# A change to a kernel

A Trainium2 kernel in raw Bass. Each change is traced through the code before it is run; then its result is given, and at the end why.

## The inputs

From the reference program:

~~~python
D_MODEL = 1024
BATCH = 1
SEQ = 512
DEPTH = 1
HGRN_KDIM = 128
HGRN_VDIM = 128
HGRN_HEADS = D_MODEL // HGRN_KDIM
HGRN_WIDTH = HGRN_HEADS * HGRN_KDIM
GLA_CHUNK = 64
SG_CHUNK = 128
SG_GROUP_CH = 128
SG_GROUPS = D_MODEL // SG_GROUP_CH
SG_WIDTH = SG_GROUPS * SG_GROUP_CH
IN_SPLITS = (HGRN_WIDTH, HGRN_WIDTH, HGRN_WIDTH, HGRN_WIDTH, HGRN_WIDTH,
             SG_WIDTH, SG_WIDTH, SG_WIDTH, D_MODEL, D_MODEL)
IN_WIDTH = 5 * HGRN_WIDTH + 3 * SG_WIDTH + 2 * D_MODEL
RMS_EPS = 1e-6
LN_EPS = 1e-5
LB_FLOOR = 1e-20
DEPTH_2 = 2
GRID_W = 64
CTX_LEN = 256
N_MIXERS = 2
BLK = 128
WINDOW = 128
ROPE_BASE = 10000.0
EPS = 1e-6
NEG_INF = -1e30
A_HEADS = 16
A_KV_HEADS = 4
A_GROUP = A_HEADS // A_KV_HEADS
A_HEAD_DIM = 64
A_WIDTH = A_HEADS * A_HEAD_DIM
A_KV_WIDTH = A_KV_HEADS * A_HEAD_DIM
A_IN = A_WIDTH + 2 * A_KV_WIDTH + A_WIDTH
B_HEADS = 16
B_NOPE = 64
B_ROPE = 32
B_V = 64
B_Q_RANK = 256
B_KV_RANK = 128
B_WIDTH = B_HEADS * B_V
_drawn_inputs = setup_inputs
def setup_inputs(seed=0):
    out = dict(first_inputs(seed))
    for name, value in second_inputs(seed + 1).items():
        if name != "x":
            out[name + "_2"] = value
    return out
def setup_inputs(seed=0):
    import zlib
    import numpy as np
    out = dict(_drawn_inputs(seed))
    spreads = {}
    factors = {'gnorm_w': 3.68,
     'ln_w': 5.623,
     'ln_b': 8.0,
     'b_s': 3.073,
     'norm_g_0_2': 8.0,
     'ada_b_0_2': 3.962,
     'a_sinks_0_2': 8.0,
     'norm_g_1_2': 8.0,
     'ada_b_1_2': 5.299,
     'b_q_norm_1_2': 8.0,
     'b_kv_norm_1_2': 8.0}
    for name, (base, spread) in spreads.items():
        noise = np.random.default_rng([zlib.crc32(name.encode()), seed]).standard_normal(out[name].shape)
        drawn = base * np.exp(spread * noise) if base else spread * noise
        out[name] = __import__('jax').numpy.asarray(drawn.astype(out[name].dtype))
    for name, factor in factors.items():
        out[name] = (out[name] * factor).astype(out[name].dtype)
    return out
~~~

## The kernel

This version passes the check below. Parts that the changes do not touch are left out, as marked.

~~~python
import concourse.bass as bass
from concourse import mybir
from contextlib import ExitStack
F32 = mybir.dt.float32
F32R = mybir.dt.float32r
U8 = mybir.dt.uint8
ACT = mybir.ActivationFunctionType
ALU = mybir.AluOpType
AX = mybir.AxisListType
P = 128
D = 1024
KT = D // P
S = 512
NT = S // P
C = 256
# ... lines 16 to 18 left out
STRIP = 256
# ... lines 20 to 28 left out
A_HEADS, A_KV, A_HD, A_GROUP = 16, 4, 64, 4
B_HEADS, B_NOPE, B_ROPE, B_V, B_QR, B_KVR = 16, 64, 32, 64, 256, 128
B_QK = B_NOPE + B_ROPE
ALL = C + S
NC = C // P
# ... lines 34 to 37 left out
    def __init__(self, before, iters, strips, counted=True):
# ... lines 39 to 44 left out
        self.t0 = before.t0 + before.iters * before.per if before else 0
        assert len(strips) % 2 == 0 and len(self.split) % 2 == 0
        self.last = before.strips[-2:] if before else ()
    def n(self, it, s):
        return len(self.strips) * it + (self.n0 + s)
    def k(self, it, s):
        return len(self.split) * it + (self.k0 + sum(i < s for i in self.split))
    def t(self, it, s):
        return self.per * it + (self.t0 + 2 * sum(i < s for i in self.split) * (self.per > 0))
# ... lines 54 to 60 left out
def block_kernel(nc, t):
    ctx = ExitStack()
    with ctx:
        place = {"at": (nc.sbuf_base + 63) // 64 * 64}
        def at(name, shape, dtype, offset):
            return nc.alloc_sbuf_tensor_at(name, shape, dtype, offset=offset)
# ... lines 67 to 71 left out
        KB = 1024
        r_raw, r_w = region(16 * KB), region(32 * KB)
        r_h, r_ya, r_yb = region(32 * KB), region(32 * KB), region(32 * KB)
        raw = at("raw", [P, 2, 2048], F32, r_raw)
        w_hi = at("w_hi", [P, 2, 2048], F32R, r_w)
        w_lo = at("w_lo", [P, 2, 2048], F32R, r_w + 16 * KB)
# ... lines 78 to 115 left out
        ident = at("ident", [P, P], F32, region(512))
# ... lines 117 to 119 left out
        yc_hi = at("yc_hi", [P, KT, C], F32R, r_yb + 16 * KB)
        yc_lo = at("yc_lo", [P, KT, C], F32R, r_yb + 24 * KB)
        q_all = at("q_all", [P, KT, ALL], F32, r_ya)
# ... lines 123 to 131 left out
        q_sk = [at(f"q_sk{n}", [P, A_GROUP, ALL], F32R, r_h + 12 * KB * n) for n in range(2)]
        kh_sk = [at(f"kh_sk{n}", [P, ALL], F32R, r_yb + 6 * KB * n) for n in range(2)]
        kl_sk = [at(f"kl_sk{n}", [P, ALL], F32R, r_yb + 6 * KB * n + 3 * KB) for n in range(2)]
        PROB = C + 3 * BLK
        prob = [at(f"prob{n}", [P, PROB], F32, b + 4 * PROB * i) for n, (b, i) in enumerate(
            [(r_h + 24 * KB, 0), (r_h + 24 * KB, 1), (r_h + 24 * KB, 2), (r_w + 8 * KB, 0), (r_w + 8 * KB, 1),
             (r_w + 8 * KB, 2), (r_w + 24 * KB, 0), (r_w + 24 * KB, 1)])]
        pT = [at(f"pT{n}", [P, S], F32, r_tmp + 2 * KB * n) for n in range(4)]
        A_QUADS = A_KV * (NC + NT)
        m_neg = at("m_neg", [P, 4 * A_QUADS], F32, r_s + 16 * KB + 4 * PROB)
# ... lines 142 to 154 stand in the diff
        ckv_lo = at("ckv_lo", [P, ALL], F32R, r_ya + 11 * KB)
        cq = at("cq", [P, 2, S], F32, r_ya + 14 * KB)
        ckv = at("ckv", [P, ALL], F32, r_ya + 18 * KB)
        kr = at("kr", [P, ALL], F32, r_ya + 21 * KB)
        cos_b = at("cos_b", [P, S], F32, r_ya + 24 * KB)
        sin_b = at("sin_b", [P, S], F32, r_ya + 26 * KB)
        vb = at("vb", [P, NC + NT, D], F32, r_yb)
        probT_b = at("probT_b", [P, 2, ALL], F32, r_yb + 24 * KB)
        q_b = at("q_b", [P, 2, S], F32, r_h + 16 * KB)
        k_b = at("k_b", [P, 2, ALL], F32, r_h + 20 * KB)
        prob_b = at("prob_b", [P, 2, ALL], F32, r_h + 26 * KB)
        o_b = at("o_b", [P, NT, D], F32, r_h)
# ... lines 167 to 199 left out
        sink8 = at("sink8", [P, A_HEADS], F32, region(64))
        mods = at("mods", [P, 2, KT], F32, region(64))
        a_small = at("a_small", [P, 2, 8], F32, region(64))
        ps = ctx.enter_context(nc.psum_tensor("ps", [P, 8, S], F32))
        def sem(name):
            return ctx.enter_context(nc.semaphore(name))
        s_raw = [sem("s_raw0"), sem("s_raw1")]
        s_hi = sem("s_hi")
        s_lo = sem("s_lo")
        s_proj = sem("s_proj")
        s_ada = sem("s_ada")
        s_adaev = sem("s_adaev")
        s_free = sem("s_free")
# ... lines 213 to 269 left out
        s_nh = sem("s_nh")
        s_nhh = sem("s_nhh")
        s_nhl = sem("s_nhl")
# ... lines 273 to 277 left out
        s_akl = sem("s_akl")
        s_aqh = sem("s_aqh")
        s_aql = sem("s_aql")
        s_aqd = sem("s_aqd")
        s_asc = sem("s_asc")
        s_amax = sem("s_amax")
        s_aneg = sem("s_aneg")
        s_aexp = sem("s_aexp")
        s_atr = sem("s_atr")
        s_aph = sem("s_aph")
        s_apl = sem("s_apl")
        s_apv = sem("s_apv")
# ... lines 290 to 296 stand in the diff
        s_tr = sem("s_tr")
        s_cpa = sem("s_cpa")
        s_cpd = sem("s_cpd")
        s_pv = sem("s_pv")
        s_oo = sem("s_oo")
        s_ot = sem("s_ot")
        s_og = sem("s_og")
# ... lines 304 to 328 left out
        a_out = Phase(a_g, 2, ("o", "o"))
        b_in = Phase(a_out, 1, ("cq", "kv"))
# ... lines 331 to 337 left out
        BLOCKS = [[(g, b) for b in quad_blocks(i)] for g, i in QUADS]
        FIRST = [sum(len(b) for b in BLOCKS[:x]) for x in range(A_QUADS + 1)]
# ... lines 340 to 359 left out
        def k_of(a, slot, n=STRIP):
            return a[:, slot, 0:KT * n].rearrange("p (k n) -> p k n", k=KT)
        @block.sync
        def _(sp):
            sp.dma_start(x_tok[:, :, :], t["x"][0, :, :].rearrange("(n p) d -> p n d", p=P)).then_inc(s_x, 16)
            sp.dma_start(ident[:, :], t["ident"]).then_inc(s_const, 16)
# ... lines 366 to 371 left out
            def load(ph, it, s, src):
                n = ph.n(it, s)
                if s >= 2 or ph.last or not (isinstance(it, int) and it == 0):
# ... lines 375 to 379 left out
                    else:
                        sp.wait_ge(s_lo, ph.k(it, s) - splits + 1)
# ... lines 382 to 449 left out
            for g in range(1, A_KV):
                for half in range(2):
                    low, up_ = slice(half * A_HD, (half + 1) * A_HD), slice((1 - half) * A_HD, (2 - half) * A_HD)
# ... lines 453 to 476 left out
        def _(act):
            def hi(ph, it, s, used=None):
                act.wait_ge(s_raw[s % 2], 16 * ph.n(it, s) + 32 - 16 * (s % 2))
                done = ph.t(it, s) - 2
# ... lines 481 to 503 left out
            def head_tiles(it, first):
                sig = 13 * it
                for s, kind in enumerate(HEAD_STRIPS):
# ... lines 507 to 516 left out
                    for j in range(2):
# ... lines 518 to 521 left out
                        bank, a, b = ps[:, j, :], tmp[:, 2 * j, :], tmp[:, 2 * j + 1, :]
# ... lines 523 to 613 left out
            act.wait_ge(s_proj, outs.t0)
            for k in range(KT):
                act.wait_ge(s_m, k // 2 + 1)
                nc.scalar.activation(h_hi[:, k, :], merged[:, k, :], ACT.Copy).then_inc(s_mh, 1)
            act.wait_ge(s_yal, KT)
            for k in range(KT):
                act.wait_ge(s_xt, KT + k + 1)
                nc.scalar.activation(xT[:, k, :], ps[:, 2 + k % 4, :], ACT.Copy).then_inc(s_xe, 1)
# ... lines 622 to 624 left out
            for k in range(KT):
                act.wait_ge(s_ct, k + 1)
                nc.scalar.activation(xcT[:, k, :], ps[:, 6 + k % 2, 0:C], ACT.Copy).then_inc(s_ctx, 1)
            cnt = {"sq": 0, "n": 0, "h": 0}
            def pair(k):
                return tmp[:, 2 * (k % 2):2 * (k % 2) + 2, :].rearrange("p a s -> p (a s)")
            def norm(srcs, ready, n):
                for k, parts in enumerate(srcs):
                    if ready[k]:
                        act.wait_ge(*ready[k])
                    if k >= 2:
                        act.wait_ge(s_nmm, cnt["sq"] - 1)
# ... lines 637 to 645 left out
                act.wait_ge(s_nms, cnt["n"])
                nc.scalar.activation(pair(1)[:, 0:n], pair(0)[:, 0:n], ACT.Sqrt).then_inc(s_nrs, 1)
            def parts(hi_of):
                for k, (dst, src) in enumerate(hi_of):
                    cnt["h"] += 1
                    act.wait_ge(s_nh, cnt["h"])
                    nc.scalar.activation(dst, src, ACT.Copy).then_inc(s_nhh, 1)
# ... lines 653 to 657 left out
            act.wait_ge(s_nhl, KT)
# ... lines 659 to 661 left out
            act.wait_ge(s_nhl, 2 * KT)
            def order(phases):
                return [(ph, it, s) for ph in phases for it in range(ph.iters) for s in range(len(ph.split))]
            def gate_sig(ph, it, s, j, ctx_):
                act.wait_ge(s_proj, ph.t(it, s) + j + 1)
# ... lines 667 to 694 left out
            def turned(u, x, n, pT):
# ... lines 696 to 699 left out
                nc.scalar.activation(pT[:, x % 2, 0:w], ps[:, 4, 0:w], ACT.Copy).then_inc(s_cpa, 1)
            def a_stage(g, piece):
                if piece == 0:
                    if g >= 2:
                        act.wait_ge(s_asc, 4 * (NC + NT) * (g - 1))
                    nc.scalar.activation(kh_sk[g % 2][:, :], k_all[:, g, :], ACT.Copy).then_inc(s_akh, 1)
                else:
                    half = piece - 1
                    heads_of = q_sk[g % 2][:, :, :].rearrange("p (m h) s -> p m h s", h=2)
                    r = slice(half * A_HD, (half + 1) * A_HD)
                    nc.scalar.activation(heads_of[r, :, half, :], q_all[r, 2 * g:2 * g + 2, :], ACT.Copy).then_inc(s_aqh, 1)
            def a_exp(x, h):
                u, n = 4 * x + h, P * len(BLOCKS[x])
                act.wait_ge(s_aneg, 2 * x + h // 2 + 1)
                p = prob[u % 8][:, 0:n]
                nc.scalar.activation(p, p, ACT.Exp, bias=m_neg[:, u:u + 1], scale=float(A_HD) ** -0.5,
                                     accum_out=p_sum[:, u:u + 1]).then_inc(s_aexp, 1)
            def a_even(c):
                act.wait_ge(s_atr, c + 1)
# ... lines 719 to 724 stand in the diff
            for x in range(A_QUADS + 1):
                even = [c for c in range(FIRST[x - 1], FIRST[x]) if c % 2 == 0] if x else []
                for h in range(A_GROUP):
                    if h != 1 and even:
# ... lines 729 to 765 stand in the diff
                    hi(b_v, 0, 0)
                elif n:
                    hi(*seq[n + 1])
                for j in range(2):
                    gate_sig(ph, it, s, j, False)
            hi(b_v, 0, 1, (s_proj, b_v.t0))
            for m in range(2):
                hi(b_up, 0, m, (s_vb, (NC + NT) * (m + 1)))
            units = [(h, i) for h in range(B_HEADS) for i in range(NT)]
            for x in range(len(units) + 1):
# ... lines 776 to 778 left out
                if x < len(units):
                    h, i = units[x]
                    exps(u, x, prob_b, ps[:, 2 * (x % 2):2 * (x % 2) + 2, :].rearrange("p a s -> p (a s)")[:, 0:ALL],
                         B_QK ** -0.5, a_small)
                    if h % 2 == 0 and i == 0 and 2 <= h // 2 + 1 < B_HEADS // 2:
                        m = h // 2 + 1
                        hi(b_up, m // 2, m % 2, (s_upe, 6 * (m - 1)))
            hi(b_out, 0, 0, (s_upe, 6 * 7))
            hi(b_out, 0, 1, (s_upe, 6 * 8))
            for k in range(KT):
                cnt["h"] += 1
                act.wait_ge(s_nh, cnt["h"])
# ... lines 791 to 797 stand in the diff
                    x = 2 * n + h
                    act.wait_ge(s_ft, x + 1)
                    nc.scalar.activation(out_tok[:, n, h * S:(h + 1) * S], ps[:, 4 + x % 2, :], ACT.Copy).then_inc(s_fe, 1)
        @block.gpsimd
        def _(pool):
            def lo(ph, it, s):
                pool.wait_ge(s_hi, ph.k(it, s) + 1)
                nc.gpsimd.tensor_tensor(w_lo[:, ph.w(s), :], raw[:, s % 2, :], w_hi[:, ph.w(s), :].bitcast(F32),
                                        ALU.subtract).then_inc(s_lo, 1)
            nc.gpsimd.memset(ones[:, :], 1.0).then_inc(s_ones, 1)
            lo(heads, 0, 0)
            for k in range(KT):
                pool.wait_ge(s_hh, k + 1)
                nc.gpsimd.tensor_tensor(h_lo[:, k, :], tmp[:, k % 2, :], h_hi[:, k, :].bitcast(F32),
                                        ALU.subtract).then_inc(s_hl, 1)
# ... lines 813 to 819 left out
            for n in range(NT):
# ... lines 821 to 823 left out
                nc.gpsimd.tensor_tensor(vs[:, n, :], vs[:, n, :], ln_b_all[:, :], ALU.add).then_inc(s_vs, 1)
                if n == 1:
                    lo(gates, 0, 2)
            def split_y(g):
                pool.wait_ge(s_ybh, g + 1)
                nc.gpsimd.tensor_tensor(yb_lo[:, g, :], tmp[:, 3, :], yb_hi[:, g, :].bitcast(F32), ALU.subtract).then_inc(s_ybl, 1)
            for g in range(GCH):
# ... lines 831 to 836 left out
                if g >= 6:
                    for k in range(4 * (g - 6), 4 * (g - 6) + 4):
                        pool.wait_ge(s_yah, k + 1)
                        nc.gpsimd.tensor_tensor(ya_lo[:, k, :], y_a[:, k, :], ya_hi[:, k, :].bitcast(F32), ALU.subtract).then_inc(s_yal, 1)
# ... lines 841 to 845 left out
            for k in range(KT):
                pool.wait_ge(s_mh, k + 1)
                nc.gpsimd.tensor_tensor(h_lo[:, k, :], merged[:, k, :], h_hi[:, k, :].bitcast(F32), ALU.subtract).then_inc(s_ml, 1)
            for n in range(1, 4):
                lo(outs, n // 2, n % 2)
            cnt = {"h": 0}
            def low(parts):
                cnt["h"] += 1
                pool.wait_ge(s_nhh, cnt["h"])
                for dst, src, high in parts:
                    last = nc.gpsimd.tensor_tensor(dst, src, high.bitcast(F32), ALU.subtract)
                last.then_inc(s_nhl, 1)
            def pair(k):
                return tmp[:, 2 * (k % 2):2 * (k % 2) + 2, :].rearrange("p a s -> p (a s)")
# ... lines 860 to 864 left out
            for k in range(KT):
                low([(hc_lo[:, k, :], tmp[:, k % 2, 0:C], hc_hi[:, k, :])])
            lo(a_q, 0, 0)
            for k in range(KT):
                low([(h_lo[:, k, :], tmp[:, k % 2, :], h_hi[:, k, :])])
            lo(a_q, 0, 1)
            lo(a_q, 1, 0)
            lo(a_q, 1, 1)
            strips(a_kv, a_g)
            lo(a_out, 0, 0)
            def k_low(g):
# ... lines 876 to 900 stand in the diff
            lo(b_in, 0, 1)
            for k in range(KT):
                low([(h_lo[:, k, :], tmp[:, k % 2, :], h_hi[:, k, :])])
            for k in range(KT):
                low([(hc_lo[:, k, :], tmp[:, k % 2, 0:C], hc_hi[:, k, :])])
            lo(b_g, 0, 0)
            for k in range(2):
                low([(cq_lo[:, k, :], tmp[:, k, :], cq_hi[:, k, :])])
            lo(b_g, 0, 1)
            low([(ckv_lo[:, :], pair(0)[:, 0:ALL], ckv_hi[:, :])])
# ... lines 911 to 920 left out
        def _(dve):
            v = nc.vector
            chain = {"n": 0}
            def link(ins):
                chain["n"] = chain["n"] + 1
                ins.then_inc(s_dve, 1)
                dve.wait_ge(s_dve, chain["n"])
            dve.sem_inc(s_y, 1)
# ... lines 929 to 932 left out
            v.tensor_tensor(lb_raw[:, :, :], lbs, lbs, ALU.subtract).then_inc(s_lbx, 1)
# ... lines 934 to 941 left out
            v.reciprocal(tmp[:, 2, :], tmp[:, 3, :]).then_inc(s_ms, 1)
# ... lines 943 to 983 left out
            def gla_keep(g, l):
                bank = 2 + 2 * (l % 2)
                v.copy_predicated(a_diag[:, :, :, :].rearrange("p h n s -> p (h n) s"),
                                  masks[:, l - 1, :].unsqueeze(1).to_broadcast([P, 2 * NT, P]),
                                  ps[:, bank:bank + 2, :].rearrange("p a (n s) -> p (a n) s", s=P)).then_inc(s_gcp_dve, 1)
            def gla_norm(g):
                dve.wait_ge(s_gla, 12 * g + 12)
                v.tensor_scalar(kb[:, :, :], ps[:, 4:6, :], 1.0 / P, RMS_EPS, ALU.mult, ALU.add).then_inc(s_gcp_dve, 1)
                dve.wait_ge(s_gcp_dve, 9 * g + 8)
                v.reciprocal(kf[:, :, :], kb[:, :, :]).then_inc(s_gms, 1)
# ... lines 994 to 999 left out
            def head_tiles(it, first):
                g = it - 1
                sig = 12 * it
                for x, s in enumerate(heads.split):
                    kind = HEAD_STRIPS[s]
                    for j in range(2):
# ... lines 1006 to 1018 left out
                        bank, a, b = ps[:, j, :], tmp[:, 2 * j, :], tmp[:, 2 * j + 1, :]
# ... lines 1020 to 1134 left out
            def residual(tiles):
                for k in tiles:
                    dve.wait_ge(s_xe, KT + k + 1)
                    dve.wait_ge(s_proj, outs.t0 + k + 1)
                    v.tensor_tensor(xT[:, k, :], xT[:, k, :], ps[:, k % 2, :], ALU.add).then_inc(s_free, 1)
            residual(range(5))
            cnt = {"n": 0, "h": 0}
            def pair(k):
                return tmp[:, 2 * (k % 2):2 * (k % 2) + 2, :].rearrange("p a s -> p (a s)")
            def norm(n_mm, banks, n, width, eps=RMS_EPS):
                cnt["n"] += 1
                cnt["h"] += n_mm
                dve.wait_ge(s_nmm, cnt["h"])
# ... lines 1148 to 1152 left out
                v.reciprocal(pair(0)[:, 0:o], pair(1)[:, 0:o]).then_inc(s_nms, 1)
                dve.wait_ge(s_nrs, cnt["n"])
# ... lines 1155 to 1166 left out
            done = {"h": 0}
            def modulate(x, n, a, o, root, rootw):
                for k in range(KT):
                    if k >= 2:
                        dve.wait_ge(s_nhl, done["h"] - 1)
                    link(v.tensor_tensor(tmp[:, k % 2, 0:n], x[:, k, :], root[:, 0:n], ALU.mult))
                    v.tensor_scalar(tmp[:, k % 2, 0:n], tmp[:, k % 2, 0:n], mods[:, o, k:k + 1], a[:, 0, k, o:o + 1],
                                    ALU.mult, ALU.add).then_inc(s_nh, 1)
# ... lines 1175 to 1194 left out
            for it in range(a_q.iters):
                for s in range(2):
                    for j in range(2):
                        m = 4 * it + 2 * s + j
                        dve.wait_ge(s_proj, a_q.t(it, s) + j + 1)
                        link(rope(ps[:, 2 * j, :], j, q_all[:, m, C:ALL], A_PERM, cos_a, sin_a, ALLP))
                        v.tensor_copy(q_all[:, m, 0:C], ps[:, 2 * j + 1, 0:C]).then_inc(s_free, 1)
            for j in range(2):
                dve.wait_ge(s_proj, a_kv.t(0, 0) + j + 1)
# ... lines 1204 to 1208 left out
                dve.sem_inc(s_free, 1)
            for j in range(2):
                dve.wait_ge(s_proj, a_kv.t(0, 1) + j + 1)
# ... lines 1212 to 1215 left out
            for it in range(a_g.iters):
                for s in range(2):
                    for j in range(2):
# ... lines 1219 to 1221 left out
                        v.tensor_tensor(g_ctx[:, m, :], ps[:, 2 * j + 1, 0:C], pair(j)[:, S:ALL], ALU.mult).then_inc(s_free, 1)
            def a_max(x, h):
# ... lines 1224 to 1227 left out
                if x >= 2 and h == 0:
                    dve.wait_ge(s_atr, FIRST[x - 1])
                src = ps[:, 2 * (u % 2):2 * (u % 2) + 2, :].rearrange("p a s -> p (a s)")[:, 0:n]
                out, peak = prob[u % 8][:, 0:n], m_raw[:, u:u + 1]
                if i == NC:
                    mk = bass.AP(tensor=mask_a[:, :].tensor, offset=mask_a[:, :].offset,
                                 ap=[mask_a[:, :].ap[0], [C + BLK, 2], [1, C]])
                    v.tensor_tensor_reduce(out=out.rearrange("p (a b) -> p a b", a=2), in0=src.rearrange("p (a b) -> p a b", a=2),
                                           in1=mk, scale=1.0, scalar=NEG_INF, op0=ALU.add, op1=ALU.max,
                                           accum_out=peak).then_inc(s_amax, 1)
                else:
                    v.tensor_tensor_reduce(out=out, in0=src, in1=mask_a[:, 0:n], scale=1.0, scalar=NEG_INF,
                                           op0=ALU.add, op1=ALU.max, accum_out=peak).then_inc(s_amax, 1)
                if h % 2:
                    dve.wait_ge(s_amax, u + 1)
# ... lines 1243 to 1259 stand in the diff
                dve.wait_ge(s_own, own["n"])
            own = {"n": 0}
            def turned(u, x, n, pT):
                dve.wait_ge(s_tr, u + 1)
                if not (isinstance(u, int) and u < 2):
                    dve.wait_ge(s_pv, u - 1)
                a, w = in_banks(n) * P, n * P
# ... lines 1267 to 1271 left out
            def weighed(u, x, dst):
                dve.wait_ge(s_pv, u + 1)
                v.tensor_scalar(dst, ps[:, 6, 0:A_HD], a_small[:, x % 2, 6:7], None, ALU.mult).then_inc(s_oo, 1)
            dve.wait_ge(s_mska, 16)
            dve.wait_ge(s_free, a_out.t0)
            link(v.tensor_scalar(sink_neg[:, :], sink8[:, :], -1.0, None, ALU.mult))
            first_q = q_sk[0][:, :, :].rearrange("p (m h) s -> p m h s", h=2)
            for half in range(2):
                low, up_ = slice(half * A_HD, (half + 1) * A_HD), slice((1 - half) * A_HD, (2 - half) * A_HD)
                dve.wait_ge(s_aqh, half + 1)
                v.tensor_tensor(first_q[up_, :, half, :], q_all[low, 0:2, :], first_q[low, :, half, :].bitcast(F32),
                                ALU.subtract).then_inc(s_aqd, 16)
            for x in range(A_QUADS + 1):
                odd = [c for c in range(FIRST[x - 1], FIRST[x]) if c % 2] if x else []
# ... lines 1286 to 1325 stand in the diff
                    if k >= 2:
                        dve.wait_ge(s_nhl, done["h"] - 1)
                    v.tensor_tensor(pair(k)[:, 0:S], ps[:, 2 * (k % 2), :], g_lat[:, k, :], ALU.mult).then_inc(s_nh, 1)
                    done["h"] += 1
                    dve.wait_ge(s_nh, done["h"])
                    dve.sem_inc(s_og, 1)
            for k in range(KT):
                j = k % 2
                dve.wait_ge(s_proj, a_out.t0 + k + 1)
                v.scalar_tensor_tensor(x1T[:, k, :], ps[:, 2 * j, :], ada_a[:, 2, k, 0:1], x1T[:, k, :], ALU.mult, ALU.add)
                v.scalar_tensor_tensor(xcT[:, k, :], ps[:, 2 * j + 1, 0:C], ada_a[:, 2, k, 1:2], xcT[:, k, :],
                                       ALU.mult, ALU.add).then_inc(s_free, 1)
# ... lines 1338 to 1342 left out
            for j in range(2):
                dve.wait_ge(s_proj, b_in.t0 + j + 1)
                v.tensor_copy(cq[:, j, :], ps[:, j, :]).then_inc(s_free, 1)
            root = norm(2, (4,), (S,), B_QR, EPS)
            for k in range(2):
                v.scalar_tensor_tensor(tmp[:, k, :], cq[:, k, :], cols("b_q_norm_1_2")[:, k:k + 1], root[:, 0:S],
                                       ALU.mult, ALU.mult).then_inc(s_nh, 1)
                done["h"] += 1
            dve.wait_ge(s_proj, b_in.t0 + 3)
            v.tensor_copy(ckv[:, C:ALL], ps[:, 0, :])
            v.tensor_copy(ckv[:, 0:C], ps[:, 1, 0:C]).then_inc(s_free, 1)
            dve.wait_ge(s_proj, b_in.t0 + 4)
# ... lines 1355 to 1358 left out
            v.scalar_tensor_tensor(pair(0)[:, S:ALL], ckv[:, S:ALL], cols("b_kv_norm_1_2")[:, 0:1], root[:, S:ALL],
                                   ALU.mult, ALU.mult).then_inc(s_nh, 1)
            done["h"] += 1
            for it in range(b_g.iters):
                for s in range(2):
                    for j in range(2):
                        m = 4 * it + 2 * s + j
                        dve.wait_ge(s_sig2, KT + m + 1)
                        v.tensor_tensor(g_lat[:, m, :], ps[:, j, :], pair(j)[:, 0:S], ALU.mult).then_inc(s_free, 1)
# ... lines 1368 to 1370 left out
            dve.wait_ge(s_free, b_v.t0)
# ... lines 1372 to 1397 left out
            for x in range(len(units) + 2):
# ... lines 1399 to 1405 left out
                if 1 <= x <= len(units):
                    turned(u - 1, x - 1, NC + NT, probT_b)
                if x >= 2:
                    h, i = units[x - 2]
                    weighed(u - 2, x - 2, o_b[:, i, h * B_V:(h + 1) * B_V])
                if 1 <= x <= len(units):
                    inverse(u - 1, x - 1)
                    keep = a_small[:, (x - 1) % 2, :]
                    link_s(v.tensor_copy(keep[:, 6:7], keep[:, 5:6]))
                if x < len(units):
# ... lines 1416 to 1422 stand in the diff
                                       ALU.mult, ALU.add).then_inc(s_free, 1)
            root = norm(KT, (2,), (S,), D, EPS)
            for k in range(KT):
                v.scalar_tensor_tensor(x1T[:, k, :], x1T[:, k, :], cols("final_g_2")[:, k:k + 1], root[:, 0:S],
                                       ALU.mult, ALU.mult).then_inc(s_nx, 1)
        @block.tensor
        def _(pe):
# ... lines 1430 to 1433 left out
            nc.tensor.transpose(ps[:, 3, 0:VROWS], vec_rows[0:VROWS, :], ident[0:VROWS, 0:VROWS]).then_inc(s_vt, 1)
# ... lines 1435 to 1449 left out
            def project(ph, it, s, j, tok, xh=h_hi, xl=h_lo, ready=None):
                pe.wait_ge(s_lo, ph.k(it, s) + 1)
                t0 = ph.t(it, s) + j
                if not (isinstance(t0, int) and t0 < 2):
                    pe.wait_ge(s_free, t0 - 1)
                wh, wl = k_of(w_hi, ph.w(s)), k_of(w_lo, ph.w(s))
                if tok:
                    for n in range(2):
                        tk = slice((2 * j + n) * P, (2 * j + n + 1) * P)
                        out = ps[:, j, n * STRIP:(n + 1) * STRIP]
                        for k in range(KT):
                            mm(out, h_hi[:, k, tk], wh[:, k, :], start=(k == 0), stop=False)
                            mm(out, h_hi[:, k, tk], wl[:, k, :], start=False, stop=False)
                            last = mm(out, h_lo[:, k, tk], wh[:, k, :], start=False, stop=(k == KT - 1))
                else:
                    c = slice(j * P, (j + 1) * P)
                    for k in range(KT):
                        if ready:
                            pe.wait_ge(ready[0], ready[1] + k + 1)
                        mm(ps[:, j, :], wh[:, k, c], xh[:, k, :], start=(k == 0), stop=False)
                        mm(ps[:, j, :], wh[:, k, c], xl[:, k, :], start=False, stop=False)
                        last = mm(ps[:, j, :], wl[:, k, c], xh[:, k, :], start=False, stop=(k == KT - 1))
                last.then_inc(s_proj, 1)
            def ada_strip(ph, it, s, bank=None):
# ... lines 1474 to 1479 left out
                bank = 6 + ph.j(s) if bank is None else bank
# ... lines 1481 to 1602 left out
            cnt = {"sq": 0, "mm": 0, "nh": 0, "nx": 0}
# ... lines 1604 to 1633 left out
            def project2(ph, it, s, j, lat, ctx_, c, kt=KT, k_n=STRIP, ready=None):
                pe.wait_ge(s_lo, ph.k(it, s) + 1)
                pe.wait_ge(s_free, ph.t(it, s) + j - 1)
                wh, wl = k_of(w_hi, s % 2, k_n), k_of(w_lo, s % 2, k_n)
                for k in range(kt):
                    if ready:
                        pe.wait_ge(ready[0], ready[1] + k + 1)
                    for o, (xh, xl) in ((ps[:, 2 * j, :], lat), (ps[:, 2 * j + 1, 0:C], ctx_)):
                        mm(o, wh[:, k, c], xh[:, k, :], start=(k == 0), stop=False)
                        mm(o, wh[:, k, c], xl[:, k, :], start=False, stop=False)
                        last = mm(o, wl[:, k, c], xh[:, k, :], start=False, stop=(k == kt - 1))
                last.then_inc(s_proj, 1)
            H, HC = (h_hi, h_lo), (hc_hi, hc_lo)
# ... lines 1647 to 1654 left out
            for j in range(2):
                pe.wait_ge(s_lo, a_kv.k(0, 1) + 1)
                pe.wait_ge(s_free, a_kv.t(0, 1) + j - 1)
                wh, wl = k_of(w_hi, 1), k_of(w_lo, 1)
                for n in range((NT, NC)[j]):
                    xh, xl = (H, HC)[j]
# ... lines 1661 to 1666 left out
                last.then_inc(s_proj, 1)
            both(a_g)
            pe.wait_ge(s_free, a_out.t0)
# ... lines 1670 to 1698 left out
            def a_scores(x, h):
                g, i = QUADS[x]
                if i == h == 0:
                    pe.wait_ge(s_akl, g + 1)
                    pe.wait_ge(s_aqd, 32 * (g + 1))
                u = 4 * x + h
                if u >= 2:
                    pe.wait_ge(s_amax, u - 1)
# ... lines 1707 to 1713 left out
            def a_turn(x, c):
                b = c - FIRST[x]
                if b == 0:
                    pe.wait_ge(s_aexp, 4 * x + 4)
# ... lines 1718 to 1722 left out
                last.then_inc(s_atr, 1)
            def a_weigh(x, c):
                g, b = BLOCKS[x][c - FIRST[x]]
                if c == FIRST[x] and x >= 2:
                    pe.wait_ge(s_aout, x - 1)
# ... lines 1728 to 1732 left out
            for x in range(A_QUADS + 1):
# ... lines 1734 to 1737 left out
                if x:
                    for c in range(FIRST[x - 1], FIRST[x]):
                        a_turn(x - 1, c)
                        if heads_left:
                            a_scores(x, heads_left.pop(0))
                        if c > FIRST[x - 1]:
                            a_weigh(x - 1, c - 1)
                for h in heads_left:
# ... lines 1746 to 1763 stand in the diff
                    if k >= 2:
                        pe.wait_ge(s_og, c0 + k - 1)
                    for i in range(tiles):
                        lat = i >= tiles - NT
                        n = i - (tiles - NT) if lat else i
# ... lines 1769 to 1786 stand in the diff
                if j == 0:
                    norm(2, [S], (4,))
            for it in range(2):
                for s in range(2):
                    for j in range(2):
# ... lines 1792 to 1798 stand in the diff
            for s in range(2):
                pe.wait_ge(s_lo, b_v.k(0, s) + 1)
                for i in range(NC + NT):
                    if nv >= 2:
                        pe.wait_ge(s_vb, nv - 1)
                    else:
                        pe.wait_ge(s_free, b_v.t0)
                    out = ps[:, nv % 2, :].rearrange("p (h c) -> p h c", c=B_V)
                    tk = slice(i * P, (i + 1) * P)
# ... lines 1808 to 1812 left out
            pe.wait_ge(s_vb, 2 * (NC + NT))
            def up(h, part, u):
                s, j = h // 2 % 2, h % 2
                if part == 0:
                    pe.wait_ge(s_lo, b_up.k0 + h // 2 + 1)
# ... lines 1818 to 1837 left out
            for x in range(len(units) + 2):
                if x < len(units):
# ... lines 1840 to 1843 left out
                    scores(x, [(col, q_b[0:B_QK, h % 2, i * P:(i + 1) * P], k_b[0:B_QK, h % 2, k0:k0 + n])
                                       for col, k0, n in score_parts([(0, ALL)])])
                if x >= 2:
                    h, i = units[x - 2]
                    weigh(x - 2, x % 2, list(range(NC + NT)), probT_b, lambda b: vb[:, b, h * B_V:(h + 1) * B_V])
                if 1 <= x <= len(units):
                    turn(x - 1, (x - 1) % 2, NC + NT, prob_b)
                if x < len(units):
# ... lines 1852 to 1860 stand in the diff
                        project(b_out, it, s, j, False, ya_hi, ya_lo)
            norm(KT, [S])
            for n in range(NT):
                for h in range(2):
                    x = 2 * n + h
                    pe.wait_ge(s_nx, KT + KT)
# ... lines 1867 to 1913 left out
~~~

## The check

Each version is built for the chip and then run in the instruction-level simulator with its race detector on. The run must end, and the outputs must be finite and agree with the reference within bounds. A version can fail by a data race, a semaphore race, a deadlock, NaN or inf, wrong values, a read of memory that it has not written, or a refusal by the build. The simulator fills memory that was never written with NaN and refuses most reads of bytes that still belong to an earlier tile. The race detector takes semaphore waits and drains, with what follows from them, as order. Queue order serves between TensorE's matmuls and transposes, except in the row-tile case below; on another engine it does not order a compute instruction's write after an earlier compute instruction's read, whatever the distance. It also counts as data races, when nothing orders them, two engines on one PSUM bank and 32-partition quadrant, reads included; two matmuls from different row tiles of one tiling mode into one bank and quadrant; and two Pool instructions in which different Q7 cores both read or both write the same 16 partitions, the cores being counted from each operand's start partition. A wait on an engine's compute instruction covers its earlier compute instructions. Most reads of SBUF or PSUM bytes last written under another tensor's name are refused, padding included.

## Change 1, to the kernel above

~~~diff
--- before.py
+++ after.py
@@ -142,13 +142,15 @@
         p_sum = at("p_sum", [P, 4 * A_QUADS], F32, r_s + 16 * KB + 4 * PROB + 384)
         m_raw = at("m_raw", [P, 4 * A_QUADS], F32, r_s + 16 * KB + 4 * PROB + 768)
         r_inv = at("r_inv", [P, 4 * A_QUADS], F32, r_s + 16 * KB + 4 * PROB + 1152)
-        r_two = at("r_two", [P, NC + NT, 2 * A_HEADS], F32R, r_w + 31 * KB)
-        sink_neg = at("sink_neg", [P, A_HEADS], F32, r_w + 31 * KB + 768)
-        sel = at("sel", [P, A_HEADS, A_HD], F32R, r_yb)
-        sel_one = at("sel_one", [P, A_HEADS], F32, r_yb + 4 * KB)
-        r_row = at("r_row", [P, ALL], F32R, r_yb + 6 * KB)
-        ga_hi = at("ga_hi", [P, KT, S], F32R, r_h)
-        ga_lo = at("ga_lo", [P, KT, S], F32R, r_h + 16 * KB)
+        e_sink = at("e_sink", [P, 4 * A_QUADS], F32, r_w + 31 * KB)
+        r_bc = [at(f"r_bc{n}", [P, A_GROUP, A_HD], F32, r_w + 29 * KB + KB * n) for n in range(2)]
+        o_gated = [at(f"o_gated{n}", [P, 2, P], F32, r_ya + 30 * KB + KB * n) for n in range(2)]
+        sink_neg = at("sink_neg", [P, A_HEADS], F32, r_w + 31 * KB + 512)
+        a_hi6 = at("a_hi6", [P, 6, ALL], F32R, r_yb + 12 * KB)
+        a_hi2 = at("a_hi2", [P, 2, ALL], F32R, r_h)
+        a_lo = at("a_lo", [P, KT, ALL], F32R, r_ya)
+        def a_hi(k):
+            return a_hi6[:, k, :] if k < 6 else a_hi2[:, k - 6, :]
         cq_hi = at("cq_hi", [P, 2, S], F32R, r_ya)
         cq_lo = at("cq_lo", [P, 2, S], F32R, r_ya + 4 * KB)
         ckv_hi = at("ckv_hi", [P, ALL], F32R, r_ya + 8 * KB)
@@ -290,7 +292,11 @@
         s_aout = sem("s_aout")
         s_asink = sem("s_asink")
         s_ainv = sem("s_ainv")
+        s_asum = sem("s_asum")
+        s_abc = sem("s_abc")
         s_arow = sem("s_arow")
+        s_agh = sem("s_agh")
+        s_agl = sem("s_agl")
         s_sc = sem("s_sc")
         s_neg = sem("s_neg")
         s_exp = sem("s_exp")
@@ -719,6 +725,11 @@
                 if c >= 4:
                     act.wait_ge(s_apv, c - 3)
                 nc.scalar.activation(pT[c % 4][:, :], ps[:, 4, :], ACT.Copy).then_inc(s_aph, 1)
+            def a_split(g):
+                act.wait_ge(s_akl, A_KV)
+                act.wait_ge(s_aout, (NC + NT) * (g + 1))
+                for k in (2 * g, 2 * g + 1):
+                    nc.scalar.activation(a_hi(k), q_all[:, k, :], ACT.Copy).then_inc(s_agh, 1)
             act.wait_ge(s_free, a_out.t0)
             for piece in range(3):
                 a_stage(0, piece)
@@ -729,37 +740,37 @@
                         a_even(even.pop(0))
                     if x < A_QUADS:
                         a_exp(x, h)
+                if x < A_QUADS:
+                    u = 4 * x
+                    act.wait_ge(s_asum, x + 1)
+                    nc.scalar.activation(e_sink[:, u:u + 4], e_sink[:, u:u + 4], ACT.Exp).then_inc(s_asink, 1)
                 g, i = divmod(x, NC + NT)
                 if i < 3 and g + 1 < A_KV:
                     a_stage(g + 1, i)
-            act.wait_ge(s_asink, 1)
-            nc.scalar.activation(m_raw[:, :], m_raw[:, :], ACT.Exp).then_inc(s_asink, 1)
-            gated = [(ga_hi[:, k, :], pair(k)[:, 0:S], yc_hi[:, k, :], pair(k)[:, S:ALL]) for k in range(KT)]
-            for a, b, c, d in gated:
-                cnt["h"] += 1
-                act.wait_ge(s_nh, cnt["h"])
-                nc.scalar.activation(a, b, ACT.Copy)
-                nc.scalar.activation(c, d, ACT.Copy).then_inc(s_nhh, 1)
+                if g == A_KV - 1 and 1 <= i <= 3:
+                    a_split(i - 1)
+            a_split(A_KV - 1)
+            act.wait_ge(s_atr, FIRST[A_QUADS])
             for n in range(1, 4):
                 hi(a_out, n // 2, n % 2)
             hi(b_in, 0, 0)
             hi(b_in, 0, 1)
             act.wait_ge(s_free, b_in.t0)
-            act.wait_ge(s_nhl, 3 * KT)
+            act.wait_ge(s_nhl, 2 * KT)
             norm([[x1T[:, k, :]] for k in range(KT)], [None] * KT, S)
             parts([(h_hi[:, k, :], tmp[:, k % 2, :]) for k in range(KT)])
-            act.wait_ge(s_nhl, 4 * KT)
+            act.wait_ge(s_nhl, 3 * KT)
             norm([[xcT[:, k, :]] for k in range(KT)], [None] * KT, C)
             parts([(hc_hi[:, k, :], tmp[:, k % 2, 0:C]) for k in range(KT)])
             hi(b_g, 0, 0)
-            act.wait_ge(s_nhl, 5 * KT)
+            act.wait_ge(s_nhl, 4 * KT)
             norm([[cq[:, k, :]] for k in range(2)], [(s_free, b_in.t0 + k + 1) for k in range(2)], S)
             parts([(cq_hi[:, k, :], tmp[:, k, :]) for k in range(2)])
-            act.wait_ge(s_nhl, 5 * KT + 2)
+            act.wait_ge(s_nhl, 4 * KT + 2)
             hi(b_g, 0, 1)
             norm([[ckv[:, :]]], [(s_free, b_in.t0 + 3)], ALL)
             parts([(ckv_hi[:, :], pair(0)[:, 0:ALL])])
-            act.wait_ge(s_nhl, 5 * KT + 3)
+            act.wait_ge(s_nhl, 4 * KT + 3)
             seq = order([b_g])
             for n, (ph, it, s) in enumerate(seq):
                 if n + 1 == len(seq):
@@ -791,7 +802,7 @@
                 nc.scalar.activation(ya_hi[:, k, :], pair(k)[:, 0:S], ACT.Copy).then_inc(s_nhh, 1)
             for n in range(2, 4):
                 hi(b_out, n // 2, n % 2)
-            act.wait_ge(s_nhl, 6 * KT + 3)
+            act.wait_ge(s_nhl, 5 * KT + 3)
             norm([[x1T[:, k, :]] for k in range(KT)], [(s_free, b_out.t0 + k + 1) for k in range(KT)], S)
             for n in range(NT):
                 for h in range(2):
@@ -876,25 +887,39 @@
                 pool.wait_ge(s_akh, g + 1)
                 nc.gpsimd.tensor_tensor(kl_sk[g % 2][:, :], k_all[:, g, :], kh_sk[g % 2][:, :].bitcast(F32),
                                         ALU.subtract).then_inc(s_akl, 1)
-            def q_low(g):
+            def q_low(g, half):
                 heads_of = q_sk[g % 2][:, :, :].rearrange("p (m h) s -> p m h s", h=2)
-                for half in range(2):
-                    r = slice(half * A_HD, (half + 1) * A_HD)
-                    pool.wait_ge(s_aqh, 2 * g + half + 1)
-                    if half:
-                        pool.wait_ge(s_aql, 2 * g - 1)
-                    else:
-                        pool.wait_ge(s_akl, g + 1)
-                    for m in range(2):
-                        q = q_all[r, 2 * g + m, :]
-                        last = nc.gpsimd.tensor_tensor(q, q, heads_of[r, m, half, :].bitcast(F32), ALU.subtract)
-                    last.then_inc(s_aql, 1)
+                r = slice(half * A_HD, (half + 1) * A_HD)
+                pool.wait_ge(s_aqh, 2 * g + half + 1)
+                pool.wait_ge(s_abc, (NC + NT) * (g - 1) + half + 2)
+                for m in range(2):
+                    q = q_all[r, 2 * g + m, :]
+                    last = nc.gpsimd.tensor_tensor(q, q, heads_of[r, m, half, :].bitcast(F32), ALU.subtract)
+                last.then_inc(s_aql, 1)
+            def a_spread(x):
+                g, i = divmod(x, NC + NT)
+                if i == 3 and g + 1 < A_KV:
+                    pool.wait_ge(s_aql, 2 * (g + 1))
+                pool.wait_ge(s_ainv, x + 1)
+                if x >= 2:
+                    pool.wait_ge(s_arow, x - 1)
+                nc.gpsimd.tensor_copy(r_bc[x % 2][:, :, :], r_inv[:, 4 * x:4 * x + 4].unsqueeze(2).to_broadcast([P, A_GROUP, A_HD])).then_inc(s_abc, 1)
+            def a_split(g):
+                for k in (2 * g, 2 * g + 1):
+                    pool.wait_ge(s_agh, k + 1)
+                    nc.gpsimd.tensor_tensor(a_lo[:, k, :], q_all[:, k, :], a_hi(k).bitcast(F32), ALU.subtract).then_inc(s_agl, 1)
             k_low(0)
-            for g in range(1, A_KV):
-                k_low(g)
-                q_low(g)
-            for k in range(KT):
-                low([(ga_lo[:, k, :], pair(k)[:, 0:S], ga_hi[:, k, :]), (yc_lo[:, k, :], pair(k)[:, S:ALL], yc_hi[:, k, :])])
+            for x in range(A_QUADS):
+                a_spread(x)
+                g, i = divmod(x, NC + NT)
+                if g + 1 < A_KV:
+                    if i == 0:
+                        k_low(g + 1)
+                    elif i <= 2:
+                        q_low(g + 1, i - 1)
+                elif 1 <= i <= 3:
+                    a_split(i - 1)
+            a_split(A_KV - 1)
             for n in range(1, 4):
                 lo(a_out, n // 2, n % 2)
             lo(b_in, 0, 0)
@@ -1243,17 +1268,30 @@
                     v.scalar_tensor_tensor(m_neg[:, u - 1:u + 1], m_raw[:, u - 1:u + 1], -float(A_HD) ** -0.5,
                                            sink_neg[:, A_GROUP * g + h - 1:A_GROUP * g + h + 1], ALU.mult,
                                            ALU.min).then_inc(s_aneg, 1)
+                if h == 3:
+                    dve.wait_ge(s_aneg, 2 * x + 2)
+                    v.tensor_tensor(e_sink[:, u - 3:u + 1], m_neg[:, u - 3:u + 1], sink8[:, A_GROUP * g:A_GROUP * (g + 1)],
+                                    ALU.add).then_inc(s_asum, 1)
             def a_odd(c):
                 dve.wait_ge(s_atr, c + 1)
                 if c >= 4:
                     dve.wait_ge(s_apv, c - 3)
                 v.tensor_copy(pT[c % 4][:, :], ps[:, 5, :]).then_inc(s_apl, 1)
+            def a_inverse(x):
+                u = 4 * x
+                dve.wait_ge(s_aexp, u + 4)
+                dve.wait_ge(s_asink, x + 1)
+                link(v.tensor_tensor(r_inv[:, u:u + 4], p_sum[:, u:u + 4], e_sink[:, u:u + 4], ALU.add))
+                v.reciprocal(r_inv[:, u:u + 4], r_inv[:, u:u + 4]).then_inc(s_ainv, 1)
             def a_done(x):
                 g, i = QUADS[x]
                 dve.wait_ge(s_apv, FIRST[x + 1])
                 gate = g_ctx[:, 2 * g:2 * g + 2, i * P:(i + 1) * P] if i < NC else g_lat[:, 2 * g:2 * g + 2, (i - NC) * P:(i - NC + 1) * P]
-                v.tensor_tensor(q_all[:, 2 * g:2 * g + 2, i * P:(i + 1) * P],
-                                ps[:, 6 + x % 2, 0:C].rearrange("p (m q) -> p m q", m=2), gate, ALU.mult).then_inc(s_aout, 1)
+                dve.wait_ge(s_arow, x + 1)
+                bank = ps[:, 6 + x % 2, :].rearrange("p (a m q) -> p a m q", a=2, m=2)
+                link(v.tensor_tensor(o_gated[x % 2][:, :, :], bank[:, 0], gate, ALU.mult))
+                v.tensor_tensor(q_all[:, 2 * g:2 * g + 2, i * P:(i + 1) * P], bank[:, 1], o_gated[x % 2][:, :, :],
+                                ALU.mult).then_inc(s_aout, 1)
             def link_s(ins):
                 own["n"] = own["n"] + 1
                 ins.then_inc(s_own, 1)
@@ -1286,40 +1324,14 @@
                 for h in range(A_GROUP):
                     if x < A_QUADS:
                         a_max(x, h)
+                    if h == 1 and x:
+                        a_inverse(x - 1)
                     if h >= 2 and odd:
                         a_odd(odd.pop(0))
                 if odd:
                     a_odd(odd.pop(0))
                 if x:
                     a_done(x - 1)
-            dve.wait_ge(s_aexp, 4 * A_QUADS)
-            by_i = "p (g i h) -> p g i h"
-            v.tensor_tensor(m_raw[:, :].rearrange(by_i, g=A_KV, h=A_GROUP), m_neg[:, :].rearrange(by_i, g=A_KV, h=A_GROUP),
-                            sink8[:, :].rearrange("p (g h) -> p g h", h=A_GROUP).unsqueeze(2).to_broadcast([P, A_KV, NC + NT, A_GROUP]),
-                            ALU.add).then_inc(s_asink, 1)
-            link(v.tensor_tensor(sel_one[0:32, :], ident[0:32, 0:A_HEADS], ident[0:32, A_HEADS:2 * A_HEADS], ALU.add))
-            link(v.tensor_copy(sel[0:32, :, :], sel_one[0:32, :].unsqueeze(2).to_broadcast([32, A_HEADS, A_HD])))
-            dve.wait_ge(s_asink, 2)
-            link(v.tensor_tensor(r_inv[:, :], p_sum[:, :], m_raw[:, :], ALU.add))
-            link(v.reciprocal(r_inv[:, :], r_inv[:, :]))
-            inv4 = r_inv[:, :].rearrange(by_i, g=A_KV, h=A_GROUP)
-            two = r_two[:, :, :].rearrange("p i (o g h) -> p o g i h", o=2, g=A_KV)
-            link(v.tensor_copy(two[:, 0, :, :, :], inv4))
-            v.tensor_tensor(two[:, 1, :, :, :], inv4, two[:, 0, :, :, :].bitcast(F32), ALU.subtract).then_inc(s_ainv, 1)
-            dve.wait_ge(s_arow, 1)
-            link(v.tensor_copy(r_row[0:32, C:ALL], ps[0:32, 4, :]))
-            v.tensor_copy(r_row[0:32, 0:C], ps[0:32, 5, 0:C]).then_inc(s_arow, 1)
-            for k in range(KT):
-                dve.wait_ge(s_ot, k + 1)
-                if k == 0:
-                    dve.wait_ge(s_aout, A_QUADS)
-                if k >= 2:
-                    dve.wait_ge(s_nhl, done["h"] - 1)
-                v.tensor_tensor(pair(k)[:, 0:S], ps[:, 2 * (k % 2), :], q_all[:, k, C:ALL], ALU.mult)
-                v.tensor_tensor(pair(k)[:, S:ALL], ps[:, 2 * (k % 2) + 1, 0:C], q_all[:, k, 0:C], ALU.mult).then_inc(s_nh, 1)
-                done["h"] += 1
-                dve.wait_ge(s_nh, done["h"])
-                dve.sem_inc(s_og, 1)
             def gated(c0):
                 for k in range(KT):
                     dve.wait_ge(s_ot, c0 + k + 1)
@@ -1416,7 +1428,7 @@
                     h, i = units[x]
                     if i < 3 and h + 1 < B_HEADS:
                         up(h + 1, i)
-            gated(KT)
+            gated(0)
             for k in range(KT):
                 dve.wait_ge(s_proj, b_out.t0 + k + 1)
                 v.scalar_tensor_tensor(x1T[:, k, :], ps[:, k % 2, :], ada_b[:, 2, k, 0:1], x1T[:, k, :],
@@ -1746,18 +1758,11 @@
                     a_scores(x, h)
                 if x:
                     a_weigh(x - 1, FIRST[x] - 1)
-            pe.wait_ge(s_ainv, 1)
-            for i in range(NC + NT):
-                o = ps[0:2 * A_HEADS, 5, i * P:(i + 1) * P] if i < NC else ps[0:2 * A_HEADS, 4, (i - NC) * P:(i - NC + 1) * P]
-                last = nc.tensor.transpose(o, r_two[:, i, :].bitcast(F32), ident[:, :])
-            last.then_inc(s_arow, 1)
-            pe.wait_ge(s_arow, 2)
-            for k in range(KT):
-                if k >= 2:
-                    pe.wait_ge(s_og, k - 1)
-                pick = sel[0:2 * A_HEADS, 2 * k:2 * k + 2, :].rearrange("p a c -> p (a c)")
-                mm(ps[:, 2 * (k % 2), :], pick, r_row[0:2 * A_HEADS, C:ALL], start=True, stop=True)
-                mm(ps[:, 2 * (k % 2) + 1, 0:C], pick, r_row[0:2 * A_HEADS, 0:C], start=True, stop=True).then_inc(s_ot, 1)
+                    pe.wait_ge(s_abc, x)
+                    for m in range(2):
+                        last = nc.tensor.transpose(ps[:, 6 + (x - 1) % 2, C + m * P:C + (m + 1) * P],
+                                                   r_bc[(x - 1) % 2][:, 2 * m:2 * m + 2, :].rearrange("p h c -> p (h c)"), ident[:, :])
+                    last.then_inc(s_arow, 1)
             def gated(first, tiles, src, c0):
                 pe.wait_ge(s_oo, first)
                 for k in range(KT):
@@ -1769,18 +1774,28 @@
                         last = nc.tensor.transpose(ps[:, 2 * (k % 2) + (0 if lat else 1), n * P:(n + 1) * P],
                                                    src[:, i, k * P:(k + 1) * P], ident[:, :])
                     last.then_inc(s_ot, 1)
-            pe.wait_ge(s_nhl, 3 * KT)
-            pe.wait_ge(s_og, KT)
+            pe.wait_ge(s_amax, 4 * A_QUADS)
             for it in range(2):
                 for s in range(2):
                     for j in range(2):
-                        project2(a_out, it, s, j, (ga_hi, ga_lo), (yc_hi, yc_lo), slice(j * P, (j + 1) * P))
+                        pe.wait_ge(s_lo, a_out.k(it, s) + 1)
+                        pe.wait_ge(s_free, a_out.t(it, s) + j - 1)
+                        wh, wl, c = k_of(w_hi, s), k_of(w_lo, s), slice(j * P, (j + 1) * P)
+                        for k in range(KT):
+                            if it == s == j == 0:
+                                pe.wait_ge(s_agl, k + 1)
+                            for o, t0, t1 in ((ps[:, 2 * j, :], C, ALL), (ps[:, 2 * j + 1, 0:C], 0, C)):
+                                xh, xl = a_hi(k)[:, t0:t1], a_lo[:, k, t0:t1]
+                                mm(o, wh[:, k, c], xh, start=(k == 0), stop=False)
+                                mm(o, wh[:, k, c], xl, start=False, stop=False)
+                                last = mm(o, wl[:, k, c], xh, start=False, stop=(k == KT - 1))
+                        last.then_inc(s_proj, 1)
             pe.wait_ge(s_free, b_in.t0)
             norm(KT, [S])
-            project(b_in, 0, 0, 0, False, ready=(s_nhl, 3 * KT))
+            project(b_in, 0, 0, 0, False, ready=(s_nhl, 2 * KT))
             norm(KT, [C])
             project(b_in, 0, 0, 1, False)
-            pe.wait_ge(s_nhl, 5 * KT)
+            pe.wait_ge(s_nhl, 4 * KT)
             pe.wait_ge(s_free, b_in.t0 + 2)
             for j in range(2):
                 project2(b_in, 0, 1, j, H, HC, slice(j * B_ROPE, j * B_ROPE + P), k_n=B_KVR + B_ROPE)
@@ -1792,7 +1807,7 @@
                         project(b_g, it, s, j, False)
                         if it == s == j == 0:
                             norm(1, [S, C], (6, 7))
-            pe.wait_ge(s_nhl, 5 * KT + 3)
+            pe.wait_ge(s_nhl, 4 * KT + 3)
             def v_cols(w, s):
                 return w[:, s, 0:D].rearrange("p (h a c) -> p h a c", a=2, c=B_V)[:, :, 1, :]
             nv = 0
@@ -1852,9 +1867,9 @@
                     h, i = units[x]
                     if i < 3 and h + 1 < B_HEADS:
                         up(h + 1, i, x)
-            gated(B_HEADS * NT, NT, o_b, KT)
-            pe.wait_ge(s_nhl, 6 * KT + 3)
-            pe.wait_ge(s_og, 2 * KT)
+            gated(B_HEADS * NT, NT, o_b, 0)
+            pe.wait_ge(s_nhl, 5 * KT + 3)
+            pe.wait_ge(s_og, KT)
             for it in range(2):
                 for s in range(2):
                     for j in range(2):
~~~

### Trace

1. Hunks in order.
- Buffers: `r_two`, `sel`, `sel_one`, `r_row`, `ga_hi/lo` go. New are `e_sink` (r_w+31 KB, 384 B), `r_bc0/1` (r_w+29/30 KB), `o_gated0/1` (r_ya+30/31 KB), `sink_neg` moved to +512 B, `a_hi6` (r_yb+12..30 KB), `a_hi2` (r_h+0..6 KB), and `a_lo` (r_ya+0..24 KB, the bytes of `q_all`).
- Semaphores: `s_asum`, `s_abc`, `s_agh`, `s_agl`.
- Scalar engine: per-quad Exp of `e_sink`, `a_split`, gated copies removed, `s_nhl` constants less KT.
- Pool: `q_low` per half, `a_spread`, `a_split`.
- Vector: `e_sink` sum, `a_inverse`, two-step `a_done`, the tail removed, `gated(0)`.
- PE: two transposes per quad into columns 256..511 of bank 6 or 7, `a_out` from `a_hi`/`a_lo`, constants less KT.

2. Placement. PROB = 640, so a `prob` buffer is 2560 B. Buffers 6 and 7 fill r_w+24..29 KB exactly. `r_bc` takes 29..31, `e_sink` ends at 31 KB+384 and `sink_neg` starts at +512. No overlap among these. `a_hi6` is 6·3072 B = 18 KB, ending at r_yb+30 KB, clear of `kh_sk/kl_sk` (0..12 KB). Lines 123 to 131, which would place `k_all` and the values, are left out. `act.wait_ge(s_akl, A_KV)` fits `k_all` under `a_hi6`; where the values lie is unseen.

3. Does the per-quad chain run without a cycle? A_QUADS = 4·6 = 24.
- x=0: vector runs `a_max(0,0..3)`, and `e_sink` after `s_aneg` ≥ 2. Two increments exist, one per odd h. `s_asum` = 1. Scalar runs four `a_exp`, then Exp, giving `s_asink` = 1.
- x=1: vector runs `a_max(1,0)`, `a_max(1,1)`, then `a_inverse(0)` on `s_aexp` 4 and `s_asink` 1, both from scalar iteration 0. `s_ainv` = 1, Pool spreads, `s_abc` = 1. PE at its end of iteration 1 waits `s_abc` 1 and gives `s_arow` 1; `a_done(0)` follows.
- Scores of quad 1 stand before that PE wait, so nothing needed for `s_ainv` lies behind it.
- x=24: no `a_max`, yet `if h == 1 and x` still runs `a_inverse(23)`, needing `s_aexp` 96 and `s_asink` 24 from scalar iteration 23.
The chain closes forward each time.

4. Can Pool's fixed order block it? Pool step 1 runs `a_spread(1)`, then `q_low(1,0)` on `s_aqh` 3 from `a_stage(1,1)`, which scalar issues at x=1. Step 3 has `a_spread(3)` waiting `s_aql` 2, Pool's own earlier work. Step 12 runs `k_low(3)`, so `s_akl` reaches 4 before scalar needs it at x=19. Step 21 runs `a_split(2)` on `s_agh` 6; scalar at x=21 waits `s_aout` 18, met in vector iteration 18. PE's wait for `s_abc` x needs Pool only through `a_spread(x-1)`. No loop is found.

5. Q7 cores. `q_low(g,1)` starts at partition 64, so cores 0..3 act on partitions that cores 4..7 serve in full-width instructions. The Trainium skill's GPSIMD page says consecutive Pool instructions are no barrier between cores. Before it: `pool.wait_ge(s_abc, (NC + NT) * (g - 1) + half + 2)`; for g=1, half=1 that is 3, the spread just issued, which covers earlier work. After it: the next Pool instruction is `a_spread(3)`, with `s_aql` ≥ 2(g+1). Fenced both sides, for g=2 (`s_abc` 9, then `s_aql` 4) and g=3 (15, then 6) too.

6. Reuse of `r_bc`: `a_spread(x)` overwrites the buffer of x−2 after `s_arow` ≥ x−1, the transposes of quad x−2. `o_gated[x%2]` is a vector write after a vector read two quads earlier, which queue order does not cover. `a_done(x)` waits `s_arow` x+1, hence PE's `a_weigh(x)`, which waited `s_aout` x−1, hence the end of `a_done(x-2)`. The order holds by that path. The read after the write inside `a_done` goes through `link`, as does `r_inv` before its reciprocal.

7. Bank 6+x%2. Weigh accumulates in columns 0..255, then the transposes fill 256..511. They follow the last `a_weigh(x-1, FIRST[x]-1)`, so clearing or setting has_written bits meets no open group there; the next quad on that bank is x+1. The exact start flags are in left-out lines. Could vector read while PE writes? `a_done` waits both `s_apv` and `s_arow` x+1, and PE returns to the bank only after `s_aout`. Each vector instruction takes one PSUM input, as the PSUM page requires: `bank[:, 0]` with `gate`, `bank[:, 1]` with `o_gated`.

8. Values. The transpose of `r_bc[:, 2m:2m+2, :]`, [128 queries, 2·64], gives row (head, channel), column query, at 256+128m. `bank[:, 1]` splits as (m q), matching `bank[:, 0]`. `r_inv` columns 4x+h follow the `a_exp` numbering, and `sink8[4g:4g+4]` matches `sink_neg`. The denominator is sum plus exp(sink + m_neg), the same quantity as before.

9. The split. `a_hi(k)` is written after `s_aout` ≥ 6(g+1), so all six blocks of `q_all[:, 2g..2g+1]` are there. Pool then writes `a_lo` in place over `q_all` after `s_agh` k+1; vector writes only later groups' slots. The DMA reads of `q_all` precede the scores (`s_aqd`), so they precede `a_done`. For `a_hi6` over `k_all`, scalar's own read in `a_stage(3,0)` is fenced through `s_akh` to Pool to `s_akl` 4. `a_hi2` lies on `q_sk0`; its write waits `s_aout` 24, after all scores. PE reads both under their own names after `s_agl` k+1. Slices are 512 and 256 wide, F32R written as F32R.

10. Weights over attention scratch. `hi(a_out, 0, 1)` covers prob 3..5, after `s_atr` FIRST[24] and `s_aout` 24. Pool's `lo(a_out,0,1)` covers prob 6/7, `r_bc`, `e_sink`, `sink_neg`; it follows `a_split(3)`, whose `s_agh` 8 comes from scalar after `s_aout` 24, itself after `s_arow` 24 and `a_inverse(23)`. PE enters banks 0..3 after `s_amax` 96, the last vector read there.

11. Removed counts. Eight `s_nh`/`s_nhh`/`s_nhl` increments vanish: 3KT→2KT, 4KT→3KT, 5KT→4KT, 6KT+3→5KT+3 all follow. `s_ot` and `s_og` lose KT, matched by `gated(0)`, `gated(..., 0)` and `s_og` KT. The norm's write of `tmp`, where `pT` lies, no longer has a gated pass before it; `act.wait_ge(s_free, b_in.t0)` puts it after all `a_out` projections and hence after every weigh. `cq_hi` over `a_lo` follows the same wait.

12. Weighing. No printed line yields a fault. The riskiest access is `a_hi6` written at x=19..21 while attention still runs; the line `act.wait_ge(s_akl, A_KV)` closes it for `k_all`, while the left-out placement of the values keeps some doubt. The forecast is that the version passes.

Verdict before the run: it passes the check (chance of passing: 77 in 100).

### Result

The version passed the check. It also gave the right result on a Trainium2 chip.

## Why change 1 passed

A near version failed with a data race:

~~~text
RaceCondition: Serialization hazard (Pool instruction with Q7 core 4 reading SBUF partitions 64-79 then Pool instruction with Q7 core 0 reading SBUF partitions 64-79): the earlier instruction is Pool instruction #132 and engine Pool is only synchronized with Pool instructions through #131 when the current instruction issues; two Q7 cores both reading, or both writing, the same 16 SBUF partitions at the same time can corrupt data and hang the Pool engine (seen on trn2 hardware). Make the Pool engine wait for the earlier instruction's completion before it issues the current one.
Earlier instruction:
[cut]
~~~

From that version to this one:

~~~diff
--- before.py
+++ after.py
@@ -892,8 +892,5 @@
                 r = slice(half * A_HD, (half + 1) * A_HD)
                 pool.wait_ge(s_aqh, 2 * g + half + 1)
-                if half:
-                    pool.wait_ge(s_aql, 2 * g - 1)
-                else:
-                    pool.wait_ge(s_akl, g + 1)
+                pool.wait_ge(s_abc, (NC + NT) * (g - 1) + half + 2)
                 for m in range(2):
                     q = q_all[r, 2 * g + m, :]
@@ -901,4 +898,7 @@
                 last.then_inc(s_aql, 1)
             def a_spread(x):
+                g, i = divmod(x, NC + NT)
+                if i == 3 and g + 1 < A_KV:
+                    pool.wait_ge(s_aql, 2 * (g + 1))
                 pool.wait_ge(s_ainv, x + 1)
                 if x >= 2:
~~~

The place most easily broken is Pool's `q_low(g, 1)`. Its operands `q_all[r, 2 * g + m, :]` start at partition 64, so Q7 core 0 serves 64-79. In the full-width `a_spread`, core 4 serves those partitions.

Pool order is `a_spread(1)`, `q_low(1, 0)`, `a_spread(2)`, `q_low(1, 1)`, `a_spread(3)`. The near version's half-1 wait, `s_aql` ≥ `2 * g - 1`, is 1 for g=1. It covers through `q_low(1, 0)` and leaves `a_spread(2)` open. The message fits: core 4 reads 64-79, then core 0 does, with Pool synchronized through #131 while the earlier instruction is #132. It names no code line, so the pair is likely `a_spread(2)` and `q_low(1, 1)`.

Here `s_abc` must reach 6·0+1+2 = 3, the third spread's own increment; for g=2 and 3 it is 9 and 15. The reverse pair, `q_low(1, 1)` then `a_spread(3)`, is closed by `pool.wait_ge(s_aql, 2 * (g + 1))`. That pair alone was not run.

The deciding rule is in the message: two Q7 cores reading, or both writing, the same 16 partitions need a completion wait between their instructions. The GPSIMD page of the Trainium skill adds that consecutive Pool instructions are no barrier.

The trace in hindsight. Step 5 decided it: it took the cores from start partition 64 and found both fences, `s_abc` 3, 9, 15 before and `s_aql` 2(g+1) after. Step 12 named `a_hi6` as the riskiest access, whereas the near version broke at step 5's place. Placement of the values (steps 2 and 12), the start flags (step 7) and the `q_all` DMA reads (step 9) rested on left-out lines. The pass settles those for the simulator, and the correct chip result agrees.

To carry over. When full-width Pool instructions are interleaved with ones starting at partition 64, check that a wait covers the immediately preceding Pool instruction at every switch, in both directions; a wait on an older instruction leaves the new neighbour open.
